# Splitting the transposed-input buffer and the output-projection weights into two halves that share slots, with earlier weight loading and new pacing in the gate pass

A Trainium2 kernel in Tile, reviewed for correctness before it was run.

## The reference

~~~python
import jax
import jax.numpy as jnp
from jax import lax
import numpy as np
D_MODEL = 1024
BATCH = 1
SEQ = 2048
DEPTH = 1
DEC_BATCH = 8
DEC_SEQ = 4
PAST_LEN = 16384
PAGE_SIZE = 128
HEAD_DIM = 64
A_Q_HEADS = 8
A_KV_HEADS = 2
A_GROUP = A_Q_HEADS // A_KV_HEADS
A_WINDOW = 128
B_DIL = ((128, 1), (512, 4), (2048, 16))
B_SLOTS = 4
B_HEADS = B_SLOTS * len(B_DIL)
BLK = 128
ROPE_THETA = 10000.0
D_FF = ((8 * D_MODEL // 3 + 127) // 128) * 128
CONV_W = 3
ALPHA = (2 * DEPTH) ** 0.25
BETA = (8 * DEPTH) ** -0.25
LN_EPS = 1e-5
NEG = -1e30
SCALE = HEAD_DIM ** -0.5
A_Q = A_Q_HEADS * HEAD_DIM
A_KV = A_KV_HEADS * HEAD_DIM
B_W = B_HEADS * HEAD_DIM
N_PROJ = A_Q + 2 * A_KV + 3 * B_W + 2 * D_MODEL
SPLIT_POINTS = (A_Q, A_Q + A_KV, A_Q + 2 * A_KV, A_Q + 2 * A_KV + B_W,
                A_Q + 2 * A_KV + 2 * B_W, A_Q + 2 * A_KV + 3 * B_W,
                A_Q + 2 * A_KV + 3 * B_W + D_MODEL)
kernel_name = 'hybrid_swa_sink_dilated_convffn_step'
def _layernorm(x, g, b):
    xf = x.astype(jnp.float32)
    mu = jnp.mean(xf, axis=-1, keepdims=True)
    var = jnp.mean(jnp.square(xf - mu), axis=-1, keepdims=True)
    return ((xf - mu) * lax.rsqrt(var + LN_EPS) * g + b).astype(x.dtype)
def _rope(x, pos):
    half = HEAD_DIM // 2
    inv = ROPE_THETA ** (-jnp.arange(half, dtype=jnp.float32) / half)
    ang = pos.astype(jnp.float32)[:, None] * inv[None, :]
    cos = jnp.cos(ang)[:, None, :]
    sin = jnp.sin(ang)[:, None, :]
    xf = x.astype(jnp.float32)
    x1, x2 = xf[..., :half], xf[..., half:]
    return jnp.concatenate([x1 * cos - x2 * sin, x2 * cos + x1 * sin], axis=-1).astype(x.dtype)
def _project(x, w_in):
    n, t, _ = x.shape
    qa, ka, va, qb, kb, vb, ga, gb = jnp.split(x @ w_in, SPLIT_POINTS, axis=-1)
    heads = lambda z: z.reshape(n, t, -1, HEAD_DIM)
    return heads(qa), heads(ka), heads(va), heads(qb), heads(kb), heads(vb), ga, gb
def _sink_logits(sink_a):
    return sink_a.astype(jnp.float32).reshape(A_KV_HEADS, A_GROUP, 1, 1)
def _sink_softmax(s, sink):
    m = jnp.maximum(jnp.max(s, axis=-1, keepdims=True), sink)
    e = jnp.exp(s - m)
    return e / (jnp.sum(e, axis=-1, keepdims=True) + jnp.exp(sink - m))
def _softmax_lse(s):
    m = jnp.max(s, axis=-1, keepdims=True)
    e = jnp.exp(s - m)
    den = jnp.sum(e, axis=-1, keepdims=True)
    return e / den, (m + jnp.log(den))[..., 0]
def _blocks(x, nb):
    pad = [(0, 0), (0, nb * BLK - x.shape[1])] + [(0, 0)] * (x.ndim - 2)
    x = jnp.pad(x, pad)
    return x.reshape(x.shape[0], nb, BLK, *x.shape[2:])
def _with_prev(xb):
    prev = jnp.pad(xb[:, :-1], [(0, 0), (1, 0)] + [(0, 0)] * (xb.ndim - 2))
    return jnp.concatenate([prev, xb], axis=2)
def _band_scores(q, k, window):
    n, t = q.shape[:2]
    nb = -(-t // BLK)
    qb = _blocks(q, nb)
    kc = _with_prev(_blocks(k, nb))
    s = jnp.einsum('nbqkgd,nbskd->nbkgqs', qb, kc, preferred_element_type=jnp.float32) * SCALE
    blk = jnp.arange(nb)[:, None, None]
    qi = jnp.arange(BLK)[None, :, None] + BLK
    si = jnp.arange(2 * BLK)[None, None, :]
    dist = qi - si
    mask = (dist >= 0) & (dist < window) & ((blk > 0) | (si >= BLK))
    return jnp.where(mask[None, :, None, None], s, NEG)
def _band_values(p, v):
    n, t = v.shape[:2]
    nb = p.shape[1]
    vc = _with_prev(_blocks(v, nb))
    o = jnp.einsum('nbkgqs,nbskd->nbqkgd', p.astype(v.dtype), vc)
    return o.reshape(n, nb * BLK, *o.shape[3:])[:, :t]
def _band_rows(r, t):
    n, nb = r.shape[:2]
    return r.transpose(0, 1, 4, 2, 3).reshape(n, nb * BLK, *r.shape[2:4])[:, :t]
def _stride_split(x, d):
    n, t = x.shape[:2]
    x = x.reshape(n, t // d, d, *x.shape[2:]).swapaxes(1, 2)
    return x.reshape(n * d, t // d, *x.shape[3:])
def _stride_merge(x, n, d):
    x = x.reshape(n, d, *x.shape[1:]).swapaxes(1, 2)
    return x.reshape(n, d * x.shape[1], *x.shape[3:])
def _combine_groups(outs, lses):
    o = jnp.stack(outs)
    wts = jax.nn.softmax(jnp.stack(lses), axis=0)
    ob = jnp.sum(wts[..., None] * o.astype(jnp.float32), axis=0).astype(o.dtype)
    return ob.reshape(ob.shape[0], ob.shape[1], B_SLOTS * HEAD_DIM)
def _merge(oa, ob, ga, gb, w_br_a, w_br_b, w_o):
    m = jax.nn.sigmoid(ga) * (oa @ w_br_a) + jax.nn.sigmoid(gb) * (ob @ w_br_b)
    return m @ w_o
def _prompt_mixer(x, w_in, sink_a, w_br_a, w_br_b, w_o):
    n, t, _ = x.shape
    pos = jnp.arange(t, dtype=jnp.int32)
    qa, ka, va, qb, kb, vb, ga, gb = _project(x, w_in)
    qa, ka, qb, kb = _rope(qa, pos), _rope(ka, pos), _rope(qb, pos), _rope(kb, pos)
    s = _band_scores(qa.reshape(n, t, A_KV_HEADS, A_GROUP, HEAD_DIM), ka, A_WINDOW)
    p = _sink_softmax(s, _sink_logits(sink_a))
    oa = _band_values(p, va).reshape(n, t, A_Q)
    la = min(A_WINDOW, t)
    kv_a = jnp.stack([ka[:, t - la:], va[:, t - la:]], axis=2)
    outs, lses, kv_b = [], [], []
    for g, (win, dil) in enumerate(B_DIL):
        hs = slice(g * B_SLOTS, (g + 1) * B_SLOTS)
        qg, kg, vg = (_stride_split(z[:, :, hs], dil) for z in (qb, kb, vb))
        s = _band_scores(qg[:, :, :, None], kg, win // dil)
        p, lse = _softmax_lse(s)
        outs.append(_stride_merge(_band_values(p, vg)[:, :, :, 0], n, dil))
        lses.append(_stride_merge(_band_rows(lse, t // dil)[..., 0], n, dil))
        lb = min(win, t)
        kv_b.append(jnp.stack([kb[:, t - lb:, hs], vb[:, t - lb:, hs]], axis=2))
    ob = _combine_groups(outs, lses)
    return _merge(oa, ob, ga, gb, w_br_a, w_br_b, w_o), kv_a, kv_b
def _sample_mixer(x, cache_a, caches_b, w_in, sink_a, w_br_a, w_br_b, w_o):
    n, t, _ = x.shape
    qpos = PAST_LEN + jnp.arange(t, dtype=jnp.int32)
    qa, ka, va, qb, kb, vb, ga, gb = _project(x, w_in)
    qa, ka, qb, kb = _rope(qa, qpos), _rope(ka, qpos), _rope(qb, qpos), _rope(kb, qpos)
    la = cache_a.shape[1]
    k_all = jnp.concatenate([cache_a[:, :, 0], ka], axis=1)
    v_all = jnp.concatenate([cache_a[:, :, 1], va], axis=1)
    kpos = PAST_LEN - la + jnp.arange(la + t, dtype=jnp.int32)
    dist = qpos[:, None] - kpos[None, :]
    mask = (dist >= 0) & (dist < A_WINDOW)
    s = jnp.einsum('nqkgd,nskd->nkgqs', qa.reshape(n, t, A_KV_HEADS, A_GROUP, HEAD_DIM), k_all,
                   preferred_element_type=jnp.float32) * SCALE
    p = _sink_softmax(jnp.where(mask, s, NEG), _sink_logits(sink_a))
    oa = jnp.einsum('nkgqs,nskd->nqkgd', p.astype(v_all.dtype), v_all).reshape(n, t, A_Q)
    kv_a = jnp.stack([ka, va], axis=2)
    outs, lses, kv_b = [], [], []
    for g, ((win, dil), cache) in enumerate(zip(B_DIL, caches_b)):
        hs = slice(g * B_SLOTS, (g + 1) * B_SLOTS)
        lb = cache.shape[1]
        kg_new, vg_new = kb[:, :, hs], vb[:, :, hs]
        k_all = jnp.concatenate([cache[:, :, 0], kg_new], axis=1)
        v_all = jnp.concatenate([cache[:, :, 1], vg_new], axis=1)
        kp = qpos[:, None] - dil * jnp.arange(win // dil, dtype=jnp.int32)[None, :]
        idx = jnp.maximum(kp - (PAST_LEN - lb), 0)
        s = jnp.einsum('nqhd,nqjhd->nhqj', qb[:, :, hs], k_all[:, idx],
                       preferred_element_type=jnp.float32) * SCALE
        p, lse = _softmax_lse(jnp.where(kp >= 0, s, NEG))
        outs.append(jnp.einsum('nhqj,nqjhd->nqhd', p.astype(v_all.dtype), v_all[:, idx]))
        lses.append(lse.transpose(0, 2, 1))
        kv_b.append(jnp.stack([kg_new, vg_new], axis=2))
    ob = _combine_groups(outs, lses)
    return _merge(oa, ob, ga, gb, w_br_a, w_br_b, w_o), kv_a, kv_b
def _post_layer(x, mix, conv_prev, ln1_g, ln1_b, w_up, conv_w, conv_b, w_down, ln2_g, ln2_b):
    h = _layernorm(ALPHA * x + mix, ln1_g, ln1_b)
    u, v = jnp.split(h @ w_up, 2, axis=-1)
    if conv_prev is None:
        conv_prev = jnp.zeros((u.shape[0], CONV_W - 1, D_FF), u.dtype)
    ext = jnp.concatenate([conv_prev.astype(u.dtype), u], axis=1)
    t = u.shape[1]
    a = sum((conv_w[j] * ext[:, j:j + t] for j in range(CONV_W)), conv_b)
    f = (jax.nn.gelu(a, approximate=False) * v) @ w_down
    return _layernorm(ALPHA * h + f, ln2_g, ln2_b), ext[:, t:]
def setup_inputs(seed: int = 0) -> dict:
    key = jax.random.key(seed)
    ks = jax.random.split(key, 20)
    def nrm(k, shape, scale=1.0):
        return jax.random.normal(k, shape, jnp.float32) * scale
    la = min(A_WINDOW, PAST_LEN)
    lb1, lb2, lb3 = (min(w, PAST_LEN) for w, _ in B_DIL)
    bo = B_SLOTS * HEAD_DIM
    return {
        'x_prompt': nrm(ks[0], (BATCH, SEQ, D_MODEL)),
        'x_sample': nrm(ks[1], (DEC_BATCH, DEC_SEQ, D_MODEL)),
        'cache_a': nrm(ks[2], (DEPTH, DEC_BATCH, la, 2, A_KV_HEADS, HEAD_DIM)),
        'cache_b1': nrm(ks[3], (DEPTH, DEC_BATCH, lb1, 2, B_SLOTS, HEAD_DIM)),
        'cache_b2': nrm(ks[4], (DEPTH, DEC_BATCH, lb2, 2, B_SLOTS, HEAD_DIM)),
        'cache_b3': nrm(ks[5], (DEPTH, DEC_BATCH, lb3, 2, B_SLOTS, HEAD_DIM)),
        'state_conv': nrm(ks[6], (DEPTH, DEC_BATCH, CONV_W - 1, D_FF)),
        'w_in': nrm(ks[7], (DEPTH, D_MODEL, N_PROJ), D_MODEL ** -0.5),
        'sink_a': nrm(ks[8], (DEPTH, A_Q_HEADS), 0.5),
        'w_br_a': nrm(ks[9], (DEPTH, A_Q, D_MODEL), A_Q ** -0.5),
        'w_br_b': nrm(ks[10], (DEPTH, bo, D_MODEL), bo ** -0.5),
        'w_o': nrm(ks[11], (DEPTH, D_MODEL, D_MODEL), BETA * D_MODEL ** -0.5),
        'ln1_g': 1.0 + nrm(ks[12], (DEPTH, D_MODEL), 0.02),
        'ln1_b': nrm(ks[13], (DEPTH, D_MODEL), 0.02),
        'w_up': nrm(ks[14], (DEPTH, D_MODEL, 2 * D_FF), D_MODEL ** -0.5),
        'conv_w': nrm(ks[15], (DEPTH, CONV_W, D_FF), CONV_W ** -0.5),
        'conv_b': nrm(ks[16], (DEPTH, D_FF), 0.02),
        'w_down': nrm(ks[17], (DEPTH, D_FF, D_MODEL), BETA * D_FF ** -0.5),
        'ln2_g': 1.0 + nrm(ks[18], (DEPTH, D_MODEL), 0.02),
        'ln2_b': nrm(ks[19], (DEPTH, D_MODEL), 0.02),
    }
def reference(x_prompt, x_sample, cache_a, cache_b1, cache_b2, cache_b3, state_conv,
              w_in, sink_a, w_br_a, w_br_b, w_o, ln1_g, ln1_b,
              w_up, conv_w, conv_b, w_down, ln2_g, ln2_b):
    hp, hs = x_prompt, x_sample
    a_p, a_s, b_p, b_s, c_p, c_s = [], [], [], [], [], []
    for l in range(DEPTH):
        ffn = (ln1_g[l], ln1_b[l], w_up[l], conv_w[l], conv_b[l], w_down[l], ln2_g[l], ln2_b[l])
        mix_p, kva_p, kvb_p = _prompt_mixer(hp, w_in[l], sink_a[l], w_br_a[l], w_br_b[l], w_o[l])
        mix_s, kva_s, kvb_s = _sample_mixer(hs, cache_a[l], (cache_b1[l], cache_b2[l], cache_b3[l]),
                                            w_in[l], sink_a[l], w_br_a[l], w_br_b[l], w_o[l])
        hp, conv_p = _post_layer(hp, mix_p, None, *ffn)
        hs, conv_s = _post_layer(hs, mix_s, state_conv[l], *ffn)
        a_p.append(kva_p)
        a_s.append(kva_s)
        b_p.append(kvb_p)
        b_s.append(kvb_s)
        c_p.append(conv_p)
        c_s.append(conv_s)
    y_prompt, y_sample = hp, hs
    cache_a_prompt = jnp.stack(a_p)
    cache_a_sample = jnp.stack(a_s)
    cache_b1_prompt = jnp.stack([b[0] for b in b_p])
    cache_b1_sample = jnp.stack([b[0] for b in b_s])
    cache_b2_prompt = jnp.stack([b[1] for b in b_p])
    cache_b2_sample = jnp.stack([b[1] for b in b_s])
    cache_b3_prompt = jnp.stack([b[2] for b in b_p])
    cache_b3_sample = jnp.stack([b[2] for b in b_s])
    state_conv_prompt = jnp.stack(c_p)
    state_conv_sample = jnp.stack(c_s)
    return (y_prompt, y_sample, cache_a_prompt, cache_a_sample, cache_b1_prompt, cache_b1_sample,
            cache_b2_prompt, cache_b2_sample, cache_b3_prompt, cache_b3_sample,
            state_conv_prompt, state_conv_sample)
_drawn_inputs = setup_inputs
def setup_inputs(seed=0):
    import zlib
    import numpy as np
    out = dict(_drawn_inputs(seed))
    spreads = {}
    factors = {'cache_b1': 4.127,
     'cache_b2': 4.112,
     'cache_b3': 4.139,
     'sink_a': 64.0,
     'ln1_g': 2.752,
     'conv_b': 8.0,
     'ln2_g': 8.426,
     'ln2_b': 8.249,
     'ln1_b': 6.27}
    for name, (base, spread) in spreads.items():
        noise = np.random.default_rng([zlib.crc32(name.encode()), seed]).standard_normal(out[name].shape)
        drawn = base * np.exp(spread * noise) if base else spread * noise
        out[name] = jnp.asarray(drawn.astype(out[name].dtype))
    for name, factor in factors.items():
        out[name] = (out[name] * factor).astype(out[name].dtype)
    return out
~~~

## The kernel before

This version passed the check below.

Parts that the change does not touch are left out, as marked.

~~~python
from contextlib import ExitStack
import numpy as np
import concourse.bass as bass
from concourse import mybir
from concourse.masks import make_identity
F32 = mybir.dt.float32
F32R = mybir.dt.float32r
AF = mybir.ActivationFunctionType
ALU = mybir.AluOpType
AX = mybir.AxisListType
PSUM = bass.MemoryType.PSUM
DRAM = bass.MemoryType.DRAM
D = 1024
SEQ = 2048
NS = 32
NT = SEQ + NS
DFF = 2816
NJ = DFF // 128
HD = 64
PAST = 16384
ALPHA = 2.0 ** 0.25
SCALE = HD ** -0.5
EPS = 1e-5
NEG = -1e30
DILS = (1, 4, 16)
GATE0 = 3072
GROUPS = ((0, 512), (512, 512), (1024, 512), (1536, 544))
THIRDS = ((0, 8), (8, 7), (15, 7))
class Net:
    def __init__(self, nc, tc, a):
        self.nc, self.tc, self.a = nc, tc, a
    def split(self, hi, lo, src, eng=None):
        self.nc.scalar.activation(hi, src, AF.Copy)
        (eng or self.nc.vector).tensor_tensor(lo, src, hi.bitcast(F32), ALU.subtract)
    def pool(self, stack, name, bufs=1, space=None, side=None):
# ... lines 36 to 42 left out
        return stack.enter_context(self.tc.tile_pool(name=name, bufs=bufs, **kw))
    def unit_list(self):
# ... lines 45 to 77 left out
        return us
    def prefetch(self, limit=None):
        if limit is not None:
            self.rawlim = limit
# ... lines 82 to 84 left out
    def load_piece(self):
        if not self.pieces:
            kk, n, ps = self.units.pop(0)
            self.pieces = [(kk, n, len(ps), at, src) for at, src in ps]
        kk, n, np_, at, src = self.pieces.pop(0)
        raw = self.buf()
        k, c = src.shape[1:]
        r3 = raw[:, :k * c].rearrange("p (k c) -> p k c", c=c)
        self.nc.sync.dma_start(r3, src)
        self.raws.append((r3, kk, n, np_, at))
    def next_unit(self, dst=None, pool=False):
        u, steps = self.unit_steps(dst, pool)
        for s in steps:
            s()
        return u
    def unit_steps(self, dst=None, pool=False):
        kk, n, np_ = self.shapes.pop(0)
        if dst is None:
            w = self.wp.tile([128, 2, 2048], F32R, tag="w", name="w")
            hi3, lo3 = [w[:, x, :kk * n].rearrange("p (k n) -> p k n", k=kk) for x in range(2)]
        else:
            hi3, lo3 = dst
        def step(q):
            e = self.nc.gpsimd if pool and q == 1 else None
            r3, _, _, _, (ks, cs) = self.raws.pop(0)
            self.split(hi3[:, ks, cs], lo3[:, ks, cs], r3, e)
            self.prefetch()
        return (hi3, lo3), [lambda q=q: step(q) for q in range(np_)]
    def build(self):
        nc, tc, a = self.nc, self.tc, self.a
        with ExitStack() as top:
# ... lines 116 to 121 left out
            with tc.manual_schedule():
                self.units = self.unit_list()
                self.shapes = [(kk, n, len(ps)) for kk, n, ps in self.units]
                self.raws = []
                self.loaded, self.loadcap = 0, 16
                self.pieces = []
                self.idn = cp.tile([128, 128], F32, name="idn")
                make_identity(nc, self.idn)
                self.mhalf = cp.tile([128, 1], F32, name="mhalf")
                nc.vector.memset(self.mhalf, -0.5)
                self.zero = cp.tile([128, 1], F32, name="zero")
                nc.vector.memset(self.zero, 0.0)
                self.oTs = cp.tile([128, 6, NS], F32, name="oTs")
                self.cw = cp.tile([128, 4, NJ], F32, name="cw")
                self.d_gate = dp.tile([NT, 2048], F32, name="d_gate")
                self.d_oa = dp.tile([512, SEQ], F32, name="d_oa")
                self.d_rec = dp.tile([128, 128], F32, name="d_rec")
                self.d_ob = dp.tile([3, 256, SEQ], F32, name="d_ob")
                self.d_md = dp.tile([3, SEQ, 8], F32, name="d_md")
                self.d_w = dp.tile([192, 128], F32, name="d_w")
                self.d_q = dp.tile([3, NS, 256], F32, name="d_q")
                self.d_v = dp.tile([4, NS, 256], F32, name="d_v")
                self.d_h = dp.tile([NT, D], F32, name="d_h")
                self.d_hT = dp.tile([8, 128, NT], F32, name="d_hT")
                self.phase1()
                self.phase2()
                self.phase3()
                self.s3.close()
    def phase1(self):
        nc, tc, a = self.nc, self.tc, self.a
        with ExitStack() as st:
            rp = ExitStack()
            self.pd = self.pool(st, "pd", bufs=2, space=PSUM)
            self.psS = self.pool(st, "psS", bufs=2, space=PSUM)
            self.psT = self.pool(st, "psT", bufs=3, space=PSUM)
            self.psO = self.pool(st, "psO", bufs=1, space=PSUM)
            self.bgq, self.wsteps = [], []
            self.R = self.pool(rp, "rp").tile([128, 8, SEQ], F32, name="R")
            self.xss = self.cpx.tile([128, 8, 64], F32R, name="xss")
            self.sqT = self.cpx.tile([128, 4, 4, NS], F32, name="sqT")
            self.skT = self.cpx.tile([128, 4, 2, NS], F32, name="skT")
            attn = ExitStack()
            self.at = self.pool(attn, "at", bufs=2, side="right")
            self.at1 = self.pool(attn, "at1", bufs=1, side="right")
            self.denA = self.at1.tile([128, 16, 8], F32, name="denA")
            self.mk = self.at1.tile([128, 384], F32, name="mk")
            nc.gpsimd.dma_start(self.mk, a["c_mask"])
            sk = self.at1.tile([128, 8], F32, name="sk")
            nc.gpsimd.dma_start(sk, a["sink_a"][0:1, :].to_broadcast([128, 8]))
            self.sk8 = self.at1.tile([128, 8], F32, name="sk8")
            nc.vector.tensor_scalar(self.sk8, sk, 1.0 / SCALE, None, ALU.mult)
            nat = [("p", slice(i * 128, (i + 1) * 128), i > 0) for i in range(16)]
            b2 = [("p", slice(512 * b + r, 512 * b + r + 509, 4), b > 0) for r in range(4) for b in range(4)]
            b3 = [("p", slice(r, r + 2033, 16), False) for r in range(16)]
            seq = []
            for kind, tiles, at in (("B0", nat, 16), ("B1", b2, 16), ("B2", b3, 16), ("A", nat, 16), ("G", nat, 3)):
                ts = [(kind, i, t) for i, t in enumerate(tiles)]
                seq += ts[:at] + [(kind, 16, ("s", None, False))] + ts[at:]
            self.gcol = {"B0": (0, 1), "B1": (1, 1), "B2": (2, 1), "A": (3, 1), "G": (4, 4)}
            self.css = []
            self.load_x(0)
            self.prefetch(6)
            self.trans_x(0)
            xs = self.make_xs(seq[0][2])
            units = [self.next_unit(pool=True) for _ in range(2)]
            self.load_cs(seq[0][2][1])
            self.load_x(1)
            units += [self.next_unit(pool=True) for _ in range(2)]
            self.jobs = []
            self.vprev = None
            sa = ExitStack()
            for n, (kind, i, t) in enumerate(seq):
                last = i == (15 if kind == "G" else 16)
                if i == (15 if kind != "G" else 12):
                    self.loadcap += 16 if kind != "G" else 10 ** 6
                    self.prefetch(6)
                self.pool_gate = kind == "G"
                nxt = seq[n + 1] if n + 1 < len(seq) else None
                nextp = [q for q in seq[n + 1:n + 3] if q[1] < 16][:1]
                newunits = []
                def after_unit(u):
                    if last and (nxt is not None or u < 3):
                        self.prefetch()
                        w, steps = self.unit_steps(pool=True)
                        newunits.append(w)
                        self.wsteps += steps
                def prep():
                    if kind == "B0" and i + 1 < 16:
# ... lines 210 to 220 left out
                    return None
                x2 = self.slot(kind, i, t, xs, units, prep, after_unit, rp)
                xs = x2 or xs
                if last:
                    units = newunits
                if i == 16 and kind != "G":
                    if kind != "A":
                        self.bgq.append(self.sample_scores(self.gcol[kind][0]))
                if kind == "G" and i == 13:
                    assert not self.jobs, "sample attention is late"
                    sa.close()
                    self.phase2_begin()
                if kind == "G" and i in (12, 13):
# ... lines 234 to 236 left out
                if kind == "G" and i == 1:
                    self.drain()
                    self.store_rec()
                    attn.close()
                    self.rawlim = 4
                    self.sa = self.pool(sa, "sa", bufs=2, side="right")
# ... lines 243 to 260 left out
    def adv_w(self, n=2):
        for s in self.wsteps[:n]:
            s()
        self.wsteps = self.wsteps[n:]
    def drain(self):
        while self.jobs:
            self.adv()
    def buf(self, np_=128):
        return self.bufp.tile([np_, 512], F32, tag="b", name="b")
    def load_cs(self, rows):
        cs = self.at.tile([128, 128], F32, tag="cs", name="cs")
        self.nc.sync.dma_start(cs, self.a["c_rope"][rows, :])
        self.css.append(cs)
    def load_x(self, i):
        self.xr = getattr(self, "xr", {})
        self.xr[i] = []
        for h in range(2):
            xr = self.buf()
            self.nc.sync.dma_start(xr, self.a["x_prompt"][0, i * 128:(i + 1) * 128, h * 512:(h + 1) * 512])
            self.xr[i].append(xr)
    def load_xs(self):
        self.xsr = []
        for h in range(2):
            xr = self.buf(NS)
            self.nc.sync.dma_start(xr, self.a["x_sample"].rearrange("b t c -> (b t) c")[:, h * 512:(h + 1) * 512])
            self.xsr.append(xr)
    def trans_x(self, i):
        nc = self.nc
        xr = self.xr.pop(i)
        for h in range(2):
            ps = self.psT.tile([128, 512], F32, tag="t", name="pst")
            for k in range(4):
                nc.tensor.transpose(ps[:, k * 128:(k + 1) * 128], xr[h][:, k * 128:(k + 1) * 128], self.idn)
            nc.scalar.activation(self.R[:, 4 * h:4 * h + 4, i * 128:(i + 1) * 128],
                                 ps.rearrange("p (k t) -> p k t", k=4), AF.Copy)
    def xs_sample(self):
        nc = self.nc
        ps = self.psT.tile([128, 512], F32, tag="t", name="pst")
        for k in range(8):
            nc.tensor.transpose(ps[:, k * NS:(k + 1) * NS], self.xsr[k // 4][:, k % 4 * 128:(k % 4 + 1) * 128], self.idn[:NS, :NS])
        p3 = ps[:, :256].rearrange("p (k t) -> p k t", k=8)
        self.split(self.xss[:, :, 0:NS], self.xss[:, :, NS:64], p3)
    def make_xs(self, t, pool=False):
        xs = self.xsp.tile([128, 2, 8, 128], F32R, tag="xs", name="xs")
        self.split(xs[:, 0], xs[:, 1], self.R[:, :, t[1]], self.nc.gpsimd if pool else None)
        return xs
    def slot(self, kind, i, t, xs, units, prep, after_unit, rp):
        nc = self.nc
        smp = t[0] == "s"
        M = 64 if smp else 128
        out = None
        late = None
        evac_at = (2, 1) if kind[0] == "B" else (2, 0)
        pace = (2,) * 8
        if kind[0] == "B":
            pace = (2,) * 8
            if i == 16:
                pace = (0, 0, 1, 1, 2, 2, 2, 2)
        if kind == "A" and i == 16:
            pace = (0, 0, 1, 1, 1, 1, 2, 2)
        for half in range(2):
            ps = self.pd.tile([128, 512], F32, tag="d", name="psd")
            for uu in range(2):
                u = half * 2 + uu
                wh, wl = units[u]
                dst = ps[:M, uu * 256:(uu + 1) * 256]
                for kh in range(2):
                    for k in range(4 * kh, 4 * kh + 4):
                        if smp:
                            ops = ((self.xss[:, k, :], wh), (self.xss[:, k, :], wl))
                        else:
                            ops = ((xs[:, 0, k, :], wh), (xs[:, 1, k, :], wh), (xs[:, 0, k, :], wl))
                        for q, (l, r) in enumerate(ops):
                            nc.tensor.matmul(dst, lhsT=l, rhs=r[:, k, :], start=(k == 0 and q == 0),
                                             stop=(k == 7 and q == len(ops) - 1))
# ... lines 336 to 339 left out
                    if (u, kh) != (3, 1):
                        self.adv_w(pace[2 * u + kh])
                    if (u, kh) == (1, 0) or ((u, kh) == (3, 0) if kind != "A" else (u, kh) == (2, 0) and i < 6):
                        self.adv_bg()
                if u == (1 if kind[0] == "B" and i == 0 else 0):
                    out = prep()
                    if kind == "G" and i == 14:
                        rp.close()
                        self.phase2_weights()
                after_unit(u)
                if kind == "G" and i == 14 and u == 2:
                    self.combine(0)
                    self.oT(0)
                if kind == "G" and i == 15 and u == 2:
                    self.load(1)
                if kind == "G" and i == 15 and u == 2:
                    self.sigmoid(0)
            if smp:
                late = lambda half=half, ps=ps: self.evac_sample(kind, half, ps)
            else:
                late = lambda half=half, ps=ps: self.evac(kind, i, t, half, ps)
        late()
        if kind != "A" or i == 16:
            self.adv_w(pace[7])
        if not smp and kind != "G":
            self.jobs.append(self.attn_a(t) if kind == "A" else self.attn_b(kind, i, t))
        return out
    def rope(self, dst, src, cs, np_, nh):
        nc = self.nc
        t2 = self.buf().rearrange("p (h d) -> p h d", d=64)
        s3 = src.rearrange("p (h d) -> p h d", d=64)
        s4 = src.rearrange("p (h s d) -> p h s d", s=2, d=32)[:, :, ::-1, :]
        for o, lo, hi in dst:
            i1 = s3[:, lo:hi]
            if len(o.shape) == 4:
                i1 = i1.rearrange("p (a b) d -> p a b d", a=o.shape[1])
                cc = cs[:np_, None, None, 0:64].to_broadcast([np_, o.shape[1], o.shape[2], 64])
            else:
                cc = cs[:np_, None, 0:64].to_broadcast([np_, hi - lo, 64])
            nc.vector.tensor_tensor(o, i1, cc, ALU.mult)
        nc.vector.tensor_tensor(t2[:np_, :nh].rearrange("p h (s d) -> p h s d", s=2), s4,
                                cs[:np_, 64:128].rearrange("p (s d) -> p s d", s=2)[:, None].to_broadcast([np_, nh, 2, 32]),
                                ALU.mult)
        for o, lo, hi in dst:
            i2 = t2[:np_, lo:hi]
            if len(o.shape) == 4:
                i2 = i2.rearrange("p (a b) d -> p a b d", a=o.shape[1])
            nc.vector.tensor_tensor(o, o, i2, ALU.add)
    def split_v(self, src):
        vs = []
        for c in range(src.shape[1] // 128):
            v = self.at.tile([128, 2, 2, 64], F32R, tag="vr", name="vr", bufs=4)
            self.nc.scalar.activation(v[:, :, 0], src[:, c * 128:(c + 1) * 128].rearrange("p (v d) -> p v d", v=2), AF.Copy)
            vs.append(v)
        for c, v in enumerate(vs):
            self.nc.vector.tensor_tensor(v[:, :, 1], src[:, c * 128:(c + 1) * 128].rearrange("p (v d) -> p v d", v=2),
                                         v[:, :, 0].bitcast(F32), ALU.subtract)
        return vs
    def gate_out(self, kind, t, ps, g0, n, rows):
        st = self.buf()
        self.nc.scalar.activation(st[:, :n], ps, AF.Copy)
        q = self.nc.gpsimd if self.pool_gate else self.nc.sync
        q.dma_start(self.d_gate[rows, g0:g0 + n], st[:, :n])
    def evac(self, kind, i, t, half, ps):
# ... lines 404 to 408 left out
        if half == 0:
            cs = self.cs = self.css.pop(0)
            q = self.at1.tile([128, 512], F32, tag="q", name="q")
            kv = self.at1.tile([128, 512], F32, tag="kv", name="kv")
            self.q, self.kv = q, kv
            if kind == "A":
                self.rope([(q.rearrange("p (r s d) -> p s r d", r=4, s=2), 0, 8)], ps, cs, 128, 8)
            else:
                self.rope([(q[:, 0:256].rearrange("p (h d) -> p h d", d=64), 0, 4),
                           (kv[:, 0:256].rearrange("p (h d) -> p h d", d=64), 4, 8)], ps, cs, 128, 8)
            return
        kv = self.kv
        if kind == "A":
            self.rope([(kv[:, 0:128].rearrange("p (h d) -> p h d", d=64), 0, 2)], ps[:, 0:128], self.cs, 128, 2)
            self.vr = self.split_v(ps[:, 128:256])
        else:
            self.vps = ps[:, 0:256]
            if kind == "B2" or i == 15 or (kind == "B1" and i % 4 == 3):
                nc.scalar.activation(kv[:, 256:512], ps[:, 0:256], AF.Copy)
            if kind == "B0" and i == 15:
# ... lines 429 to 439 left out
    def evac_sample(self, kind, half, ps):
# ... lines 441 to 449 left out
        if half == 0:
            self.cs_s = self.at.tile([NS, 128], F32, tag="cs", name="css")
            nc.sync.dma_start(self.cs_s, a["c_rope"][rows, :])
            q = self.at1.tile([NS, 512], F32, tag="q", name="sq")
# ... lines 454 to 470 left out
    def sample_qkT(self, g, q, kv, s):
# ... lines 472 to 479 left out
        ps = self.psT.tile([128, 512], F32, tag="t", name="pst")
# ... lines 481 to 486 left out
    def softmax_pair(self, sps, nk, mask, m, nm, den, cols, accum=True, init=None):
        nc = self.nc
        P = self.at.tile([128, 2, 256], F32, tag="P", name="P")
# ... lines 490 to 499 left out
    def transpose_p(self, P, order):
        nc = self.nc
        ps = self.psT.tile([128, 512], F32, tag="t", name="pst")
        PT = self.at.tile([128, 2, 512], F32R, tag="PT", name="PT")
# ... lines 504 to 518 left out
    HALF = ((0, slice(0, 64), slice(64, 128)), (1, slice(64, 128), slice(0, 64)))
    def split_q(self, q3):
        nc = self.nc
        n = q3.shape[1]
        qT = [self.at1.tile([128, 4, 128], F32R, tag="qT%d" % x, name="qT") for x in range(2)]
# ... lines 524 to 528 left out
    def split_k(self, k3, cur):
        nc = self.nc
        n = k3.shape[1]
        if not hasattr(self, "kH"):
            self.kH = [self.at1.tile([128, 2, 2, 128], F32R, name="kH%d" % x) for x in range(2)]
            self.kL = [self.at1.tile([128, 2, 2, 128], F32R, name="kL%d" % x) for x in range(2)]
# ... lines 535 to 542 left out
    def qk(self, qT, sl, nk, pairs):
        nc = self.nc
        tiles = [self.psS.tile([128, 512], F32, tag="s", name="pss") for _ in range(2)]
# ... lines 546 to 552 left out
    def attn_b(self, kind, i, t):
# ... lines 554 to 558 left out
        ps = self.psT.tile([128, 512], F32, tag="t", name="pst")
# ... lines 560 to 562 left out
        ps = self.psO.tile([128, 512], F32, tag="o", name="pst")
# ... lines 564 to 570 left out
        md = self.at.tile([128, 8], F32, tag="m8", name="md")
        nm = self.at.tile([128, 8], F32, tag="nm", name="nm")
# ... lines 573 to 582 left out
        O = self.buf()
        for x in range(2):
            yield
            ops = self.psT.tile([128, 512], F32, tag="t", name="pso") if x else self.psO.tile([128, 512], F32, tag="o", name="pso")
# ... lines 587 to 595 left out
    def attn_a(self, t):
# ... lines 597 to 603 left out
        ps = self.psT.tile([128, 512], F32, tag="t", name="pst")
        for p in range(4):
            nc.tensor.transpose(ps[:, p * 128:(p + 1) * 128], q[:, p * 128:(p + 1) * 128], self.idn)
        pk = self.psS.tile([128, 512], F32, tag="s", name="pst")
# ... lines 608 to 612 left out
        m = self.at.tile([128, 8], F32, tag="m8", name="m8")
        nm = self.at.tile([128, 8], F32, tag="nm", name="nm")
# ... lines 615 to 617 left out
        def softmax(r, x, sps):
            c = 4 * x + 2 * r
            P = self.at.tile([128, 2, 257], F32, tag="P", name="P")
# ... lines 621 to 651 left out
        ops = self.psO.tile([128, 512], F32, tag="o", name="pso")
# ... lines 653 to 659 left out
        O = self.buf()
# ... lines 661 to 665 left out
        ops = self.psO.tile([128, 512], F32, tag="o", name="pso")
# ... lines 667 to 670 left out
    def store_rec(self):
        nc = self.nc
        nc.vector.reciprocal(self.denA, self.denA)
        ps = self.psT.tile([128, 512], F32, tag="t", name="pst")
# ... lines 675 to 683 left out
    def sample_scores(self, g):
        nc, a = self.nc, self.a
        if g == 0:
            self.S = self.cpx.tile([128, 3, 4, NS], F32, name="S")
        steps = [(b, th) for b in range(8) for th in range(2)]
        def load(b, th):
            K = self.buf()
# ... lines 691 to 716 left out
    def sample_attn(self):
# ... lines 718 to 722 left out
        skc = sa1.tile([128, 2], F32, name="skc")
        for c in range(2):
            nc.sync.dma_start(skc[:, c:c + 1], a["sink_a"][0, 4 * c:4 * c + 4].rearrange("(h o) -> h o", o=1)[:, None, :].to_broadcast([4, 32, 1]))
        Z = sa1.tile([128, 64 + 16 * 132], F32R, name="Z")
        Z0 = sa1.tile([128, 4, 128], F32R, name="Z0")
        nc.gpsimd.tensor_copy(Z, self.zero.to_broadcast([128, 64 + 16 * 132]))
        nc.gpsimd.tensor_copy(Z0, self.zero[:, None, :].to_broadcast([128, 4, 128]))
        S = self.S
# ... lines 731 to 734 left out
        vn = sa1.tile([NS, 4, 256], F32, name="vn")
# ... lines 736 to 738 left out
        for i in range(2):
            K = self.buf()
# ... lines 741 to 754 left out
        for i in range(2):
            ps = self.psT.tile([128, 512], F32, tag="t", name="pst")
            for b in range(4):
                nc.tensor.transpose(ps[:, b * 128:(b + 1) * 128], ka[i][:, b * 128:(b + 1) * 128], self.idn)
            K = self.buf()
# ... lines 760 to 764 left out
        for part in (1, 2, 0):
            ps = self.psS.tile([128, 512], F32, tag="s", name="pss")
            gs = (0, 1, 2) if part == 0 else (3,)
            W = 160 * len(gs)
# ... lines 769 to 785 left out
            P = self.buf()
            st = sa1.tile([128, 8], F32, tag="st%d" % part, name="sst")
# ... lines 788 to 801 left out
        PT = sa1.tile([128, 5, 128], F32, name="sPT")
        PN = sa1.tile([NS, 5, 128], F32, name="sPN")
        psA = self.psT.tile([128, 512], F32, tag="t", name="pst")
        psB = self.psT.tile([128, 512], F32, tag="t", name="pst")
# ... lines 806 to 812 left out
        psA = self.psT.tile([128, 512], F32, tag="t", name="pst")
        psB = self.psT.tile([128, 512], F32, tag="t", name="pst")
# ... lines 815 to 823 left out
        oB = self.psO.tile([128, 512], F32, tag="o", name="pso")
# ... lines 825 to 827 left out
        def loadv(n):
# ... lines 829 to 831 left out
            V = vt[n] = self.buf()
# ... lines 833 to 852 left out
        def splitv(n):
# ... lines 854 to 856 left out
            V = split[n] = sa.tile([128, 2, 512], F32R, tag="V", name="V", bufs=2)
# ... lines 858 to 862 left out
        for n, (g, hf, b, th) in enumerate(parts):
            splitv(n + 1)
            V = split.pop(n)
# ... lines 866 to 880 left out
        for i in range(2):
            V = self.buf()
# ... lines 883 to 886 left out
        sel = sa1.tile([128, 64], F32, name="sel")
# ... lines 888 to 890 left out
        oA = self.psO.tile([128, 512], F32, tag="o", name="pso")
# ... lines 892 to 897 left out
        PA = PT[:, 3:5].rearrange("p a (h c) -> p (a h) c", h=4)
# ... lines 899 to 912 left out
    def weights_b(self):
# ... lines 914 to 918 left out
        M = t[:, 0:64].rearrange("p (i c) -> p i c", i=16)
        e, s = [t[:, o:o + 192].rearrange("p (g i c) -> p g i c", g=3, i=16) for o in (64, 256)]
        for _ in range(4):
            yield
        nc.vector.tensor_tensor(M, st[:, 0, :, 0:4], st[:, 1, :, 0:4], ALU.max)
        nc.vector.tensor_tensor(M, M, st[:, 2, :, 0:4], ALU.max)
        for g in range(3):
            nc.vector.tensor_tensor(e[:, g], st[:, g, :, 0:4], M, ALU.subtract)
# ... lines 927 to 936 left out
        ps = self.psT.tile([128, 512], F32, tag="t", name="pst")
# ... lines 938 to 942 left out
    def lnorm_a(self, z, np_):
        nc = self.nc
        bs = self.cpx.tile([128, 2, 6], F32, tag="bs", name="bs", bufs=2)
        mv = self.cpx.tile([128, 4], F32, tag="mv", name="mv", bufs=3)
# ... lines 947 to 949 left out
        nc.vector.tensor_scalar(mv[:np_, 2:3], mv[:np_, 1:2], EPS, None, ALU.add)
        nc.gpsimd.tensor_tensor(mv[:np_, 3:4], mv[:np_, 2:3], self.mhalf[:np_], ALU.pow)
        return mv
    def lnorm_b(self, z, mv, np_, fast=False):
        nc = self.nc
        e = nc.vector if fast else nc.gpsimd
        for c in range(2):
            v, cs = z[c][:np_], slice(c * 512, (c + 1) * 512)
            nc.vector.tensor_scalar(v, v, mv[:np_, 0:1], mv[:np_, 3:4], ALU.subtract, ALU.mult)
        for c in range(2):
            v, cs = z[c][:np_], slice(c * 512, (c + 1) * 512)
            e.tensor_tensor(v, v, self.gam[:np_, cs], ALU.mult)
            e.tensor_tensor(v, v, self.bet[:np_, cs], ALU.add)
    def split_mm(self, ps, M, h, l, wh, wl, first, last):
        ops = ((h, wh), (l, wh), (h, wl)) if M == 128 else ((h[:, :2 * M], wh), (h[:, :2 * M], wl))
        for q, (x, w) in enumerate(ops):
            self.nc.tensor.matmul(ps[:x.shape[1]], lhsT=x, rhs=w, start=(first and q == 0), stop=(last and q == len(ops) - 1))
    def lower(self, ps, M):
# ... lines 968 to 970 left out
    TILES = [(i * 128, 128) for i in range(16)] + [(SEQ, NS)]
    def phase2_begin(self):
        self.sta = ExitStack()
        self.p2a = self.pool(self.sta, "p2a", side="right")
        self.S = {}
        self.load(0)
        self.loadg(0, 0)
        self.loadg(0, 1)
    def phase2_weights(self):
        self.wost = ExitStack()
        self.WO = self.pool(self.wost, "wop").tile([128, 2, 8, 1024], F32R, name="WO")
        for c in range(4):
            cs = slice(c * 256, c * 256 + 256)
            self.wsteps += self.unit_steps((self.WO[:, 0, :, cs], self.WO[:, 1, :, cs]), True)[1]
    def norm_rows(self, g, b):
        t = self.xsp.tile([128, 2, 1024], F32, tag="xs", name="gb")
        for n, x in enumerate((g, b)):
            self.nc.sync.dma_start(t[:, n], self.a[x][0:1, :].to_broadcast([128, D]))
        self.gam, self.bet = t[:, 0], t[:, 1]
    def load(self, i):
# ... lines 991 to 993 left out
        if M == 128:
            d["oa"] = self.p2a.tile([128, 4, 128], F32, tag="oa", name="oa")
# ... lines 996 to 1001 left out
            wb = d["wb"] = self.p2a.tile([128, 3, 2, 128], F32, tag="wb", name="wb")
# ... lines 1003 to 1005 left out
            ob = d["ob"] = self.p2a.tile([128, 3, 2, 128], F32, tag="ob", name="ob")
            nc.sync.dma_start(ob[:, 0], self.d_ob[0].rearrange("(c p) t -> p c t", p=128)[:, :, r0:r0 + M])
            for g in (1, 2):
                n = DILS[g]
                w = SEQ // n
                for c in range(2):
                    src = self.d_ob[g, c * 128:(c + 1) * 128, :].rearrange("p (r j) -> p r j", r=n)
                    nc.sync.dma_start(ob[:, g, c].rearrange("p (r j) -> p r j", r=n), src[:, :, r0 // n:(r0 + M) // n])
    def loadg(self, i, n):
        r0, M = self.TILES[i]
        ga = self.p2a.tile([128, 2, 512], F32, tag="ga", name="ga", bufs=3)
        self.nc.sync.dma_start(ga[:M], self.d_gate[r0:r0 + M, :].rearrange("p (s n c) -> p s n c", s=2, n=2)[:, :, n])
        self.S[i]["ga%d" % n] = ga
    def conv_consts(self):
# ... lines 1020 to 1024 left out
        ps = self.psT.tile([128, 512], F32, tag="t", name="pst")
# ... lines 1026 to 1028 left out
    def sigmoid(self, i, ns=(0, 1)):
        M = self.TILES[i][1]
# ... lines 1031 to 1044 left out
    def oT(self, i):
# ... lines 1046 to 1048 left out
        o = d["oT"] = self.p2a.tile([128, 2, 6, 128], F32R, tag="oT", name="oT")
        if M != 128:
            self.split(o[:, 0, :, :M], o[:, 0, :, M:2 * M], self.oTs)
            return
        nc.vector.tensor_tensor(d["oa"], d["oa"], d["rb"], ALU.mult)
        self.split(o[:, 0, 0:4], o[:, 1, 0:4], d["oa"])
        self.split(o[:, 0, 4:6], o[:, 1, 4:6], d["wb"][:, 0])
    def phase2(self):
        nc, tc, a = self.nc, self.tc, self.a
        p2a, S, tiles = self.p2a, self.S, self.TILES
        ps2 = ExitStack()
        psB = self.pool(ps2, "psB", bufs=3, space=PSUM)
        psW = self.pool(ps2, "psW", bufs=2, space=PSUM)
        psT = self.pool(ps2, "psT2", bufs=3, space=PSUM)
        WO = self.WO
        N = len(tiles)
# ... lines 1065 to 1071 left out
        def branches(i):
# ... lines 1073 to 1075 left out
            m = d["m"] = p2a.tile([128, D], F32, tag="m", name="m")
            for n in range(2):
                ga = d["ga%d" % n]
                if i:
                    self.sigmoid(i, (n,))
                cs = slice(n * 512, (n + 1) * 512)
                for s in range(2):
                    ps = psB.tile([128, 512], F32, tag="b", name="psb")
                    kk = 4 if s == 0 else 2
                    for k in range(kk):
                        if s == 0:
                            wh, wl = brA[n][0][:, k, :], brA[n][1][:, k, :]
                        else:
                            wh, wl = brB[0][:, k, cs], brB[1][:, k, cs]
                        kc = k if s == 0 else 4 + k
                        self.split_mm(ps, M, o[:, 0, kc], o[:, 1, kc], wh, wl, k == 0, k == kk - 1)
                    if M == 128:
                        nc.vector.tensor_tensor(ga[:, s], ps, ga[:, s], ALU.mult)
                    else:
                        t = self.lower(ps, M)
                        nc.vector.tensor_tensor(t[:M], ps[:M], t[:M], ALU.add)
                        nc.vector.tensor_tensor(ga[:M, s], t[:M], ga[:M, s], ALU.mult)
                    self.adv_w(2)
                nc.gpsimd.tensor_tensor(m[:M, cs], ga[:M, 0], ga[:M, 1], ALU.add)
                if i + 1 < N:
                    self.loadg(i + 1, n)
                if n == 0 and i < N - 1:
                    self.combine(i + 1)
        def mT(i):
            r0, M = tiles[i]
            d = S[i]
            t = d["mT"] = self.xsp.tile([128, 2, 8, 128], F32R, tag="xs", name="mT")
            for h in range(2):
                ps = psT.tile([128, 512], F32, tag="t", name="pst2")
                for c in range(4):
                    nc.tensor.transpose(ps[:, c * M:(c + 1) * M], d["m"][:M, (4 * h + c) * 128:(4 * h + c + 1) * 128], self.idn[:M, :M])
                p3 = ps[:, :4 * M].rearrange("p (c t) -> p c t", c=4)
                hs = slice(4 * h, 4 * h + 4)
                self.split(t[:, 0, hs, :M], t[:, 1, hs] if M == 128 else t[:, 0, hs, M:2 * M], p3)
        def outproj(i):
            r0, M = tiles[i]
            d = S[i]
            t = d["mT"]
            z = d["z"]
            for n in range(2):
                cs = slice(n * 512, (n + 1) * 512)
                ps = psW.tile([128, 512], F32, tag="w", name="psw")
                for k in range(8):
                    self.split_mm(ps, M, t[:, 0, k], t[:, 1, k], WO[:, 0, k, cs], WO[:, 1, k, cs], k == 0, k == 7)
                nc.vector.scalar_tensor_tensor(z[n][:M], z[n][:M], ALPHA, ps[:M], ALU.mult, ALU.add)
                if M != 128:
                    lo = self.lower(ps, M)
                    nc.vector.tensor_tensor(z[n][:M], z[n][:M], lo[:M], ALU.add)
            d["mv"] = self.lnorm_a(z, M)
        def norm(i):
# ... lines 1131 to 1133 left out
            for n in range(2):
                nc.gpsimd.dma_start(self.d_h[r0:r0 + M, n * 512:(n + 1) * 512], d["z"][n][:M])
        def hT(i):
            r0, M = tiles[i]
            d = S.pop(i)
            for h in range(2):
                t = self.cpx.tile([128, 4, 128], F32, tag="xss" if h else "sqT", name="hTo")
                ps = psT.tile([128, 512], F32, tag="t", name="pst2")
                for c in range(4):
                    nc.tensor.transpose(ps[:, c * M:(c + 1) * M], d["z"][h][:M, c * 128:(c + 1) * 128], self.idn[:M, :M])
                nc.scalar.activation(t, ps.rearrange("p (c t) -> p c t", c=4), AF.Copy)
                nc.gpsimd.dma_start(self.d_hT[4 * h:4 * h + 4, :, r0:r0 + M].rearrange("k p t -> p k t"), t)
        brA, brB = (self.br[0], self.br[2]), self.br[1]
        for i in range(N + 1):
# ... lines 1148 to 1163 left out
            if i == N:
                self.sta.close()
                self.phase3_begin()
            if i > 0:
# ... lines 1168 to 1172 left out
        norm(N - 1)
        ps2.close()
        self.wost.close()
    TM = 544
    def load_h_raw(self, g, k):
# ... lines 1178 to 1181 left out
    def split_h(self, h, k, r):
        self.split(h[:, 0, k, :512], h[:, 1, k, :512], r)
    def phase3_begin(self):
        nc, a = self.nc, self.a
        self.s3 = ExitStack()
        self.hp = self.pool(self.s3, "hp", side="right")
        self.h = self.hp.tile([128, 2, 8, self.TM], F32R, tag="h", name="h3")
# ... lines 1189 to 1191 left out
        for k in range(8):
            self.split_h(self.h, k, rs.pop(0))
            if k + 3 < 8:
                rs.append(self.load_h_raw(0, k + 3))
        self.prefetch(6)
    def phase3(self):
        nc, tc, a = self.nc, self.tc, self.a
        TM = self.TM
        hp = self.hp
        with ExitStack() as st:
# ... lines 1202 to 1204 left out
            mix = self.xsp.tile([128, 2048], F32, tag="xs", name="mix")
# ... lines 1206 to 1224 left out
            def state_trans(c, ssr):
                ps = psU.tile([128, 512], F32, tag="u", name="psu")
# ... lines 1227 to 1230 left out
            def state_out():
                for j0 in range(0, NJ, 4):
                    so = self.buf(18)
                    n = min(4, NJ - j0)
                    ps = psU.tile([128, 512], F32, tag="u", name="psu")
# ... lines 1236 to 1241 left out
            def up(g, j, h):
# ... lines 1243 to 1246 left out
                def mm(c0):
                    out = []
                    for (b0, b1) in ch:
                        ps = psU.tile([128, 512], F32, tag="u", name="psu")
# ... lines 1251 to 1257 left out
                W = T - NS if lastg else T
                EW = 2 + W + (48 if lastg else 0)
                ext = p3.tile([128, 564], F32, tag="ext", name="ext", bufs=1)
# ... lines 1261 to 1273 left out
                ac = p3.tile([128, 564], F32, tag="ac", name="ac", bufs=1)
                L = EW - 2
# ... lines 1276 to 1288 left out
                gt = p3.tile([128, 2 * TM], F32R, tag="gt", name="gt", bufs=9)
# ... lines 1290 to 1316 left out
            def ln_last(y, bs, x):
                o, M = GROUPS[-1][0] + 128 * x, 128 if x < 4 else NS
                mv = self.cpx.tile([128, 4], F32, tag="mv", name="mv", bufs=3)
# ... lines 1320 to 1340 left out
            for g, (t0, T) in enumerate(GROUPS):
# ... lines 1342 to 1345 left out
                for ti, j0, nj in js:
                    nextj = THIRDS[ti + 1][0] if ti < 2 else None
                    for j in range(j0, j0 + nj):
# ... lines 1349 to 1358 left out
                        if j == 6:
                            assert ln is None
                            yt = p3.tile([128, 4, D], F32, tag="y", name="y", bufs=1)
# ... lines 1362 to 1369 left out
                    if ti == 2 and not lastg:
                        hn = hp.tile([128, 2, 8, TM], F32R, tag="h", name="h3")
# ... lines 1372 to 1376 left out
                    if not final:
                        cnt = 0
                        for c in range(4):
                            w = ups.pop(0)
                            for x0 in range(0, len(tl), 2):
                                xs = tl[x0:x0 + 2]
                                pss = [psD.tile([128, 256], F32, tag="dn", name="psdn") for _ in xs]
# ... lines 1384 to 1397 left out
                        if tail is not None:
                            ps = psU.tile([128, 512], F32, tag="u", name="psu")
# ... lines 1400 to 1403 left out
                    else:
# ... lines 1405 to 1409 left out
                        for x in order:
                            o, M = tl[x]
                            bs = self.cpx.tile([128, 4, 6], F32, tag="bs4", name="bs4", bufs=2)
                            for c in range(4):
                                ps = psU.tile([128, 512], F32, tag="u", name="psdf")[:, 0:256]
# ... lines 1415 to 1431 left out
_INS = ["x_prompt", "x_sample", "cache_a", "cache_b1", "cache_b2", "cache_b3", "state_conv", "w_in", "sink_a",
        "w_br_a", "w_br_b", "w_o", "ln1_g", "ln1_b", "w_up", "conv_w", "conv_b", "w_down", "ln2_g", "ln2_b"]
_OUTS = [("y_prompt", (2048, 1024), (1, 2048, 1024)), ("y_sample", (32, 1024), (8, 4, 1024)),
# ... lines 1435 to 1439 left out
def consts():
    pos = np.concatenate([np.arange(SEQ), PAST + np.tile(np.arange(4), 8)]).astype(np.float32)
# ... lines 1442 to 1459 left out
def kernel(**inputs):
# ... lines 1461 to 1465 left out
    for name, v in [(n, inputs[n]) for n in _INS] + list(consts().items()):
        v = np.ascontiguousarray(v)
        arrays["in_" + name] = v
        a[name] = nc.dram_tensor("in_" + name, v.shape, mybir.dt.from_np(v.dtype), kind="ExternalInput").ap()
    for name, shape, _ in _OUTS:
        a[name] = nc.dram_tensor("out_" + name, shape, F32, kind="ExternalOutput").ap()
# ... lines 1472 to 1476 left out
~~~

## The change

The change loads the first half of the output-projection weights while the gate pass still runs, instead of waiting for the whole transposed input `R` to become free. `R` becomes two 32 KiB tiles with tags `r0` and `r1`. Each half of `WO` takes the slot of the `R` half that is finished, the first at gate tile 8 and the second at gate tile 14. A lighter `pace` spreads the weight splits over the gate slots, and the loads and combines around the start of phase 2 are moved to even out the work.

~~~diff
--- before.py
+++ after.py
@@ -155,9 +155,11 @@
             self.psS = self.pool(st, "psS", bufs=2, space=PSUM)
             self.psT = self.pool(st, "psT", bufs=3, space=PSUM)
             self.psO = self.pool(st, "psO", bufs=1, space=PSUM)
             self.bgq, self.wsteps = [], []
-            self.R = self.pool(rp, "rp").tile([128, 8, SEQ], F32, name="R")
+            self.rp = self.pool(rp, "rp")
+            self.R = [self.rp.tile([128, 8, SEQ // 2], F32, tag="r%d" % h, name="R") for h in range(2)]
+            self.wost = rp
             self.xss = self.cpx.tile([128, 8, 64], F32R, name="xss")
             self.sqT = self.cpx.tile([128, 4, 4, NS], F32, name="sqT")
             self.skT = self.cpx.tile([128, 4, 2, NS], F32, name="skT")
             attn = ExitStack()
@@ -195,8 +197,13 @@
                 if i == (15 if kind != "G" else 12):
                     self.loadcap += 16 if kind != "G" else 10 ** 6
                     self.prefetch(6)
                 self.pool_gate = kind == "G"
+                if kind == "G" and i == 7 and t[0] == "p":
+                    self.loadcap += 8
+                    self.prefetch(2)
+                if kind == "G" and i == 8:
+                    self.WO = [self.wo_tile(0)]
                 nxt = seq[n + 1] if n + 1 < len(seq) else None
                 nextp = [q for q in seq[n + 1:n + 3] if q[1] < 16][:1]
                 newunits = []
                 def after_unit(u):
@@ -290,9 +297,9 @@
         for h in range(2):
             ps = self.psT.tile([128, 512], F32, tag="t", name="pst")
             for k in range(4):
                 nc.tensor.transpose(ps[:, k * 128:(k + 1) * 128], xr[h][:, k * 128:(k + 1) * 128], self.idn)
-            nc.scalar.activation(self.R[:, 4 * h:4 * h + 4, i * 128:(i + 1) * 128],
+            nc.scalar.activation(self.R[i // 8][:, 4 * h:4 * h + 4, i % 8 * 128:(i % 8 + 1) * 128],
                                  ps.rearrange("p (k t) -> p k t", k=4), AF.Copy)
     def xs_sample(self):
         nc = self.nc
         ps = self.psT.tile([128, 512], F32, tag="t", name="pst")
@@ -301,9 +308,19 @@
         p3 = ps[:, :256].rearrange("p (k t) -> p k t", k=8)
         self.split(self.xss[:, :, 0:NS], self.xss[:, :, NS:64], p3)
     def make_xs(self, t, pool=False):
         xs = self.xsp.tile([128, 2, 8, 128], F32R, tag="xs", name="xs")
-        self.split(xs[:, 0], xs[:, 1], self.R[:, :, t[1]], self.nc.gpsimd if pool else None)
+        s, e, d = t[1].start, t[1].stop, t[1].step or 1
+        at = 0
+        for h, R in enumerate(self.R):
+            o = h * (SEQ // 2)
+            lo, hi = max(s - o, 0) if s >= o else (s - o) % d, min(e - o, SEQ // 2)
+            if lo >= hi:
+                continue
+            n = (hi - lo - 1) // d + 1
+            self.split(xs[:, 0, :, at:at + n], xs[:, 1, :, at:at + n], R[:, :, slice(lo, lo + (n - 1) * d + 1, d)],
+                       self.nc.gpsimd if pool else None)
+            at += n
         return xs
     def slot(self, kind, i, t, xs, units, prep, after_unit, rp):
         nc = self.nc
         smp = t[0] == "s"
@@ -317,8 +334,10 @@
             if i == 16:
                 pace = (0, 0, 1, 1, 2, 2, 2, 2)
         if kind == "A" and i == 16:
             pace = (0, 0, 1, 1, 1, 1, 2, 2)
+        if kind == "G" and i < 14:
+            pace = (0, 0, 1, 0, 0, 1, 0, 0)
         for half in range(2):
             ps = self.pd.tile([128, 512], F32, tag="d", name="psd")
             for uu in range(2):
                 u = half * 2 + uu
@@ -343,15 +362,14 @@
                         self.adv_bg()
                 if u == (1 if kind[0] == "B" and i == 0 else 0):
                     out = prep()
                     if kind == "G" and i == 14:
-                        rp.close()
                         self.phase2_weights()
                 after_unit(u)
                 if kind == "G" and i == 14 and u == 2:
                     self.combine(0)
                     self.oT(0)
-                if kind == "G" and i == 15 and u == 2:
+                if kind == "G" and i == 15 and u == 0:
                     self.load(1)
                 if kind == "G" and i == 15 and u == 2:
                     self.sigmoid(0)
             if smp:
@@ -976,13 +994,15 @@
         self.load(0)
         self.loadg(0, 0)
         self.loadg(0, 1)
     def phase2_weights(self):
-        self.wost = ExitStack()
-        self.WO = self.pool(self.wost, "wop").tile([128, 2, 8, 1024], F32R, name="WO")
-        for c in range(4):
+        self.WO.append(self.wo_tile(1))
+    def wo_tile(self, h):
+        W = self.rp.tile([128, 2, 8, 512], F32R, tag="r%d" % h, name="WO")
+        for c in range(2):
             cs = slice(c * 256, c * 256 + 256)
-            self.wsteps += self.unit_steps((self.WO[:, 0, :, cs], self.WO[:, 1, :, cs]), True)[1]
+            self.wsteps += self.unit_steps((W[:, 0, :, cs], W[:, 1, :, cs]), True)[1]
+        return W
     def norm_rows(self, g, b):
         t = self.xsp.tile([128, 2, 1024], F32, tag="xs", name="gb")
         for n, x in enumerate((g, b)):
             self.nc.sync.dma_start(t[:, n], self.a[x][0:1, :].to_broadcast([128, D]))
@@ -1098,9 +1118,9 @@
                     self.adv_w(2)
                 nc.gpsimd.tensor_tensor(m[:M, cs], ga[:M, 0], ga[:M, 1], ALU.add)
                 if i + 1 < N:
                     self.loadg(i + 1, n)
-                if n == 0 and i < N - 1:
+                if n == (i == 0) and i < N - 1:
                     self.combine(i + 1)
         def mT(i):
             r0, M = tiles[i]
             d = S[i]
@@ -1120,9 +1140,9 @@
             for n in range(2):
                 cs = slice(n * 512, (n + 1) * 512)
                 ps = psW.tile([128, 512], F32, tag="w", name="psw")
                 for k in range(8):
-                    self.split_mm(ps, M, t[:, 0, k], t[:, 1, k], WO[:, 0, k, cs], WO[:, 1, k, cs], k == 0, k == 7)
+                    self.split_mm(ps, M, t[:, 0, k], t[:, 1, k], WO[n][:, 0, k], WO[n][:, 1, k], k == 0, k == 7)
                 nc.vector.scalar_tensor_tensor(z[n][:M], z[n][:M], ALPHA, ps[:M], ALU.mult, ALU.add)
                 if M != 128:
                     lo = self.lower(ps, M)
                     nc.vector.tensor_tensor(z[n][:M], z[n][:M], lo[:M], ALU.add)
~~~

## The check

The check is the build for the chip, then a run in the instruction-level simulator with its race detector on. The run must end, and the outputs must be finite and agree with the reference within bounds. The ways it can end:

A. it passes
B. a data race: two accesses to the same memory (SBUF, PSUM or DRAM) that nothing orders, a PSUM bank conflict among them
C. a semaphore race: a wait that different increments can meet, or an increment or clear that is not ordered with a wait and can change what the wait sees
D. deadlock or hang: instructions wait on each other for ever, whether the build finds the cycle, the simulator stops, or the run times out
E. NaN or inf turns up in an output or on the way
F. wrong values: finite, but they differ from the reference by more than the check allows
G. a read of memory that was never written or still holds another tile's data, or an access out of bounds
H. the build refuses the kernel: no space, an operand or instruction that the hardware rules do not allow, or a check of the builder such as low-precision accumulation
I. the chip stops the program with an error

## The review, before the run

**Slots of R and WO: safe.** An `R` half is 8·1024·4 = 32 KiB per partition and a `WO` half is 2·8·512·4 = 32 KiB, so tags `r0` and `r1` fit both. `R[0]` is last read when xs for tile 7 is made, before slot 8. `R[1]` is last read in `out = prep()` of slot 14, just before `phase2_weights()`. `self.wost = rp` closes at the end of phase 2, where `wop` closed before.

**`make_xs` indices: safe.**
- Natural tile 7 gives lo=896, hi=1024 in half 0 and an empty range in half 1. Tile 8 gives an empty range in half 0 and 0..128 in half 1.
- B1 with b=1, r=3 gives 515..1024, which is 128 elements, and half 1 is empty.
- B2 gives 64 elements from each half; the second half spans r..r+1009, at most 1024.

**`outproj`: safe.** `WO[n][:, 0, k]` is 512 wide. The four units are popped in order, two at slot 8, two at slot 14, then the branch units at slot 15.

**Loads at slot 7: safe in count.** `loadcap` goes from 80 to 88, which is eight pieces, or two units of four. Slots 8 to 11 run two steps each, which makes eight.

**Phase 2 moves: safe.** `load(1)` at slot 15, u=0 still follows `combine(0)` and `oT(0)` at slot 14. `n == (i == 0)` only delays `combine(1)` to n=1.

**Shared `b` buffers: some doubt.** Two raw pieces now stay live during sample attention, where none did before. The pool's size is not shown.

**Pacing of weight splits: least trust.** `if kind == "G" and i < 14: pace = (0, 0, 1, 0, 0, 1, 0, 0)` also covers gate slot 0. That slot inherits unfinished splits from the last A slot.
- A unit is 8·256 = 2048 elements per partition and a raw buffer holds 512, so a unit has four steps. The four G units make 16 steps, queued by `after_unit` during A i=16.
- That slot uses `(0, 0, 1, 1, 1, 1, 2, 2)`. It runs 1+1+1+1+2 inside the loop and 2 after `late()`, which is 8 steps. Units 0 and 1 are complete; units 2 and 3 have no piece written.
- No flush is visible between `units = newunits` and the next `slot` call.
- With the old pace of 2, slot 0 ran 2+2+2+2 steps at indices 0 to 3. All eight remaining steps finished exactly before the u=2 matmuls.
- With the new pace, indices 0 and 1 run nothing, index 2 runs one step and index 3 runs nothing. When u=2 starts, only piece 0 of unit 2 exists. Index 5 adds piece 1, after all the u=2 matmuls. Unit 3 has no piece when its matmuls are issued.
- The six leftover steps run in slots 1, 2 and 16, after the reads they should feed.

The matmuls `rhs=r[:, k, :]` therefore read parts of `w` tiles that have not been written. Those slots last held the weights of the A pass. Tile orders conflicting accesses as the code issues them, so it cannot pull a later split ahead of an earlier matmul that reads the same bytes; it would make that split wait behind the read. The simulator refuses bytes that still belong to an earlier tile. The read of unit 3 before any write might already be rejected at build. Only a call to `adv_w` in the omitted lines could rescue this, and the old paces fit the need so exactly that such a call is unlikely.

The fix is to keep pace 2 for gate slot 0, for example by limiting the light pace to `0 < i < 14`.

**Numerics:** the arithmetic is unchanged; `split` only runs on smaller pieces.

Chances: A 0.13, B 0.02, C 0.01, D 0.10, E 0.03, F 0.05, G 0.57, H 0.08, I 0.01.

Forecast: G.

## The result

The version read memory that it had not written, or went out of bounds.

~~~text
RuntimeError: Attempt to read data for sbuf tensor w_14561 (id: 1419) accessed memory that's potentially conflicting with
  - w_10439 (line 103, 
~~~

## The repair

A later version passed the same check. Against the failing version:

~~~diff
--- before.py
+++ after.py
@@ -329,19 +329,19 @@
         late = None
         evac_at = (2, 1) if kind[0] == "B" else (2, 0)
         pace = (2,) * 8
         if kind[0] == "B":
             pace = (2,) * 8
             if i == 16:
                 pace = (0, 0, 1, 1, 2, 2, 2, 2)
         if kind == "A" and i == 16:
             pace = (0, 0, 1, 1, 1, 1, 2, 2)
-        if kind == "G" and i < 14:
+        if kind == "G" and 8 <= i < 14:
             pace = (0, 0, 1, 0, 0, 1, 0, 0)
         for half in range(2):
             ps = self.pd.tile([128, 512], F32, tag="d", name="psd")
             for uu in range(2):
                 u = half * 2 + uu
                 wh, wl = units[u]
                 dst = ps[:M, uu * 256:(uu + 1) * 256]
                 for kh in range(2):
                     for k in range(4 * kh, 4 * kh + 4):
~~~

## Why

The fault is the new condition `if kind == "G" and i < 14:` with `pace = (0, 0, 1, 0, 0, 1, 0, 0)`. `pace` sets how many queued weight splits `adv_w` runs after each half unit. The light pace was fitted to the `WO` splits queued at `i == 8`, but the condition also takes in gate slot 0, which still owes splits for its own weights.

**What slot 0 inherits.** The last A slot is the sample slot, `i == 16`. There `after_unit` calls `unit_steps` for the four gate units. A projection unit holds 8·256 = 2048 values per partition and a raw buffer holds 512, so a unit has four steps, 16 in all. The pace there, `(0, 0, 1, 1, 1, 1, 2, 2)`, gives 1+1+1+1+2 inside the loop and 2 more through `self.adv_w(pace[7])`. That is eight steps: units 0 and 1 are complete, units 2 and 3 untouched.

**Before the change.** Pace 2 at indices 0 to 3 of gate slot 0 runs the other eight steps. They end just before the matmuls of `u == 2`.

**After the change.** Indices 0, 1 and 3 run nothing and index 2 runs one step. When `u == 2` starts, unit 2 has one of its four pieces. The matmuls read `rhs=r[:, k, :]` for all eight `k` over all 256 columns, so they reach parts no split has written. Index 5 adds a second piece after those matmuls. Unit 3 has no piece when `u == 3` reads it. The other six steps come in gate slots 1, 2 and the sample slot, two each. A split that stands later in the code cannot feed an earlier read.

**The message.** It names a read of `w_14561` that conflicts with `w_10439 (line 103`. Counting down from the last left-out marker before `load_piece`, line 103 is `w = self.wp.tile([128, 2, 2048], F32R, tag="w", name="w")` in `unit_steps`. Both names are therefore weight tiles of one tag, and the unwritten bytes still belonged to the older one.

**The repair.** Its only changed line is `if kind == "G" and 8 <= i < 14:`. Gate slot 0 gets pace 2 back and the eight inherited steps are done in time. From slot 8 on, the light pace still runs two steps per slot, which finishes the eight `WO` steps in slots 8 to 11. This is a cure: the data is written before it is read. By the printed code, the lower bound of 8 matters only for slot 0, because no splits are queued in slots 1 to 7 once slot 0 has emptied the queue. By that count `0 < i < 14` would do as well (not run).

The rest of the change, namely the halves of `R`, the shared tags `r0` and `r1`, the indices in `make_xs`, `outproj` and the moved loads, is the same in the passing version and has no part in the fault.

**Not settled.** The message is cut off and gives no instruction. By the code the reader is unit 2, since its matmuls come first and `with tc.manual_schedule():` keeps the written order. Which earlier unit `w_10439` was is not shown either.

## On a chip

Yes, by the code: the matmuls would use whatever the earlier weight unit left in the slot, so the gate columns of unit 2 would be wrong for the first two prompt tiles and those of unit 3 for the first three, probably without an error. This rests on the code and the count of steps; no chip run is shown.

## The review in hindsight

The forecast of G was right, and so was the cause. The deciding step was to take the split queue across the border between two passes: 16 steps queued, 8 run in the last A slot, 8 left, and then the new pace against the `u == 2` reads. The remark that the old pace finished "exactly before the u=2 matmuls" made a hidden flush in the left-out lines unlikely, and the repair bears it out.

One statement went further than the code allowed. "Those slots last held the weights of the A pass" depends on the number of `w` buffers, which is left out, and the message gives only the tile name. The proposed bound `0 < i < 14` differs from the one used, but by the step count it comes to the same.

## What to carry to other kernels

When a change slows the rate at which queued producer steps are issued, count the steps still in the queue at the first trip the new rate covers, not only those the change adds. Lay the running total of steps beside each read that needs them, half unit by half unit. A rate that used to finish exactly in time has no slack, so the range of trips for the new rate should begin where its own work is queued.
